# Down projection: block sums for the "made" weight pieces formed by a broadcast load and an accumulating DMA on the Pool queue instead of a Vector add

A Trainium2 kernel in raw Bass, reviewed for correctness before it was run.

## The reference

~~~python
import jax, jax.numpy as jnp
from jax import lax
import numpy as np
D_MODEL = 2048
BATCH = 1
SEQ = 256
DEPTH = 1
N_MEM = 256
MLA_HEADS = 16
QK_NOPE_DIM = 128
QK_ROPE_DIM = 64
V_HEAD_DIM = 128
KV_LORA_RANK = 512
QK_HEAD_DIM = QK_NOPE_DIM + QK_ROPE_DIM
SOFTMAX_SCALE = QK_HEAD_DIM ** -0.5
ROPE_THETA = 10000.0
Q_BLOCK = 128
LRU_WIDTH = D_MODEL
LRU_BLOCKS = 16
LRU_BLOCK_DIM = LRU_WIDTH // LRU_BLOCKS
LRU_CONV_WIDTH = 4
LRU_C = 8.0
X_HEADS = 4
X_HEAD_DIM = 128
D_FF = 5632
FFN_CONV_WIDTH = 3
EPS = 1e-6
Q_COLS = MLA_HEADS * QK_HEAD_DIM
IN_SIZES = (Q_COLS, KV_LORA_RANK, QK_ROPE_DIM, LRU_WIDTH, LRU_WIDTH, D_MODEL, D_MODEL)
IN_COLS = sum(IN_SIZES)
IN_SPLIT_IDX = tuple(int(v) for v in np.cumsum(IN_SIZES)[:-1])
kernel_name = "hybrid_mla_rglru_gated_merge_layer"
def rmsnorm(x, g):
    x32 = x.astype(jnp.float32)
    y = x32 * lax.rsqrt(jnp.mean(x32 * x32, axis=-1, keepdims=True) + EPS)
    return (y * g.astype(jnp.float32)).astype(x.dtype)
def rope_tables(positions):
    inv_freq = ROPE_THETA ** (-jnp.arange(0, QK_ROPE_DIM, 2, dtype=jnp.float32) / QK_ROPE_DIM)
    ang = positions.astype(jnp.float32)[..., None] * inv_freq
    return jnp.cos(ang), jnp.sin(ang)
def apply_rope(x, cos, sin):
    x32 = x.astype(jnp.float32)
    x1, x2 = jnp.split(x32, 2, axis=-1)
    out = jnp.concatenate([x1 * cos - x2 * sin, x2 * cos + x1 * sin], axis=-1)
    return out.astype(x.dtype)
def causal_dwconv(x, w, b):
    k_width = w.shape[0]
    s = x.shape[1]
    xp = jnp.pad(x, ((0, 0), (k_width - 1, 0), (0, 0)))
    acc = b
    for k in range(k_width):
        acc = acc + xp[:, k:k + s] * w[k]
    return acc
def mla_attention(q_in, ckv, k_rope, positions, g_ckv, w_ukv):
    b, s, _ = q_in.shape
    cos, sin = rope_tables(positions)
    q = q_in.reshape(b, s, MLA_HEADS, QK_HEAD_DIM)
    q_nope, q_rope = q[..., :QK_NOPE_DIM], q[..., QK_NOPE_DIM:]
    q_rope = apply_rope(q_rope, cos[:, :, None], sin[:, :, None])
    q = jnp.concatenate([q_nope, q_rope], axis=-1)
    k_rope = apply_rope(k_rope, cos, sin)
    kv = (rmsnorm(ckv, g_ckv) @ w_ukv).reshape(b, s, MLA_HEADS, QK_NOPE_DIM + V_HEAD_DIM)
    k_nope, v = kv[..., :QK_NOPE_DIM], kv[..., QK_NOPE_DIM:]
    k = jnp.concatenate([k_nope, jnp.broadcast_to(k_rope[:, :, None], (b, s, MLA_HEADS, QK_ROPE_DIM))], axis=-1)
    n_blocks = s // Q_BLOCK
    q_blocks = q.reshape(b, n_blocks, Q_BLOCK, MLA_HEADS, QK_HEAD_DIM).transpose(1, 0, 2, 3, 4)
    starts = jnp.arange(n_blocks, dtype=jnp.int32) * Q_BLOCK
    k_idx = jnp.arange(s, dtype=jnp.int32)
    def one_block(args):
        qb, start = args
        sc = jnp.einsum('bqhd,bkhd->bhqk', qb, k).astype(jnp.float32) * SOFTMAX_SCALE
        q_idx = start + jnp.arange(Q_BLOCK, dtype=jnp.int32)
        mask = q_idx[:, None] >= k_idx[None, :]
        p = jax.nn.softmax(jnp.where(mask, sc, -jnp.inf), axis=-1)
        return jnp.einsum('bhqk,bkhd->bqhd', p.astype(v.dtype), v)
    o = lax.map(one_block, (q_blocks, starts))
    return o.transpose(1, 0, 2, 3, 4).reshape(b, s, MLA_HEADS * V_HEAD_DIM)
def rg_lru(x, w_rg, b_rg, w_ig, b_ig, lam):
    b, s, w = x.shape
    xh = x.reshape(b, s, LRU_BLOCKS, LRU_BLOCK_DIM)
    r = jax.nn.sigmoid(jnp.einsum('bshi,hij->bshj', xh, w_rg) + b_rg).reshape(b, s, w)
    i = jax.nn.sigmoid(jnp.einsum('bshi,hij->bshj', xh, w_ig) + b_ig).reshape(b, s, w)
    log_a = -LRU_C * r.astype(jnp.float32) * jax.nn.softplus(-lam.astype(jnp.float32))
    a = jnp.exp(log_a)
    u = jnp.sqrt(-jnp.expm1(2.0 * log_a)) * (i * x).astype(jnp.float32)
    def combine(left, right):
        a1, b1 = left
        a2, b2 = right
        return a1 * a2, a2 * b1 + b2
    _, h = lax.associative_scan(combine, (a, u), axis=1)
    return h.astype(x.dtype)
def setup_inputs(seed: int = 0) -> dict:
    key = jax.random.key(seed)
    ks = jax.random.split(key, 32)
    f32 = jnp.float32
    def nrm(k, shape, fan_in):
        return jax.random.normal(k, shape, f32) * (fan_in ** -0.5)
    def gain(k, shape):
        return 1.0 + 0.05 * jax.random.normal(k, shape, f32)
    def bias(k, shape):
        return 0.01 * jax.random.normal(k, shape, f32)
    L = DEPTH
    x = jax.random.normal(ks[0], (BATCH, SEQ, D_MODEL), f32)
    mem = jax.random.normal(ks[1], (BATCH, N_MEM, D_MODEL), f32)
    offset = jax.random.randint(ks[2], (BATCH, 1), 0, 1024, dtype=jnp.int32)
    positions = offset + jnp.arange(SEQ, dtype=jnp.int32)[None, :]
    a0 = jax.random.uniform(ks[3], (L, LRU_WIDTH), f32, 0.9, 0.999)
    sig = a0 ** (1.0 / LRU_C)
    lru_lambda = jnp.log(sig) - jnp.log1p(-sig)
    return {
        "x": x,
        "mem": mem,
        "positions": positions,
        "g_pre_mix": gain(ks[4], (L, D_MODEL)),
        "g_post_mix": gain(ks[5], (L, D_MODEL)),
        "w_in": nrm(ks[6], (L, D_MODEL, IN_COLS), D_MODEL),
        "g_ckv": gain(ks[7], (L, KV_LORA_RANK)),
        "w_ukv": nrm(ks[8], (L, KV_LORA_RANK, MLA_HEADS * (QK_NOPE_DIM + V_HEAD_DIM)), KV_LORA_RANK),
        "w_o_mla": nrm(ks[9], (L, MLA_HEADS * V_HEAD_DIM, D_MODEL), MLA_HEADS * V_HEAD_DIM),
        "w_conv_lru": nrm(ks[10], (L, LRU_CONV_WIDTH, LRU_WIDTH), LRU_CONV_WIDTH),
        "b_conv_lru": bias(ks[11], (L, LRU_WIDTH)),
        "w_rg": nrm(ks[12], (L, LRU_BLOCKS, LRU_BLOCK_DIM, LRU_BLOCK_DIM), LRU_BLOCK_DIM),
        "b_rg": bias(ks[13], (L, LRU_BLOCKS, LRU_BLOCK_DIM)),
        "w_ig": nrm(ks[14], (L, LRU_BLOCKS, LRU_BLOCK_DIM, LRU_BLOCK_DIM), LRU_BLOCK_DIM),
        "b_ig": bias(ks[15], (L, LRU_BLOCKS, LRU_BLOCK_DIM)),
        "lru_lambda": lru_lambda,
        "w_o_lru": nrm(ks[16], (L, LRU_WIDTH, D_MODEL), LRU_WIDTH),
        "w_out": nrm(ks[17], (L, D_MODEL, D_MODEL), D_MODEL),
        "g_pre_x": gain(ks[18], (L, D_MODEL)),
        "g_post_x": gain(ks[19], (L, D_MODEL)),
        "g_mem": gain(ks[20], (L, D_MODEL)),
        "w_cq": nrm(ks[21], (L, D_MODEL, X_HEADS * X_HEAD_DIM), D_MODEL),
        "w_ck": nrm(ks[22], (L, D_MODEL, X_HEADS * X_HEAD_DIM), D_MODEL),
        "w_cv": nrm(ks[23], (L, D_MODEL, X_HEADS * X_HEAD_DIM), D_MODEL),
        "w_co": nrm(ks[24], (L, X_HEADS * X_HEAD_DIM, D_MODEL), X_HEADS * X_HEAD_DIM),
        "g_pre_ffn": gain(ks[25], (L, D_MODEL)),
        "g_post_ffn": gain(ks[26], (L, D_MODEL)),
        "w_up": nrm(ks[27], (L, D_MODEL, 2 * D_FF), D_MODEL),
        "w_fconv": nrm(ks[28], (L, FFN_CONV_WIDTH, 2 * D_FF), FFN_CONV_WIDTH),
        "b_fconv": bias(ks[29], (L, 2 * D_FF)),
        "w_down": nrm(ks[30], (L, D_FF, D_MODEL), D_FF),
    }
def reference(x, mem, positions, g_pre_mix, g_post_mix, w_in, g_ckv, w_ukv, w_o_mla,
              w_conv_lru, b_conv_lru, w_rg, b_rg, w_ig, b_ig, lru_lambda, w_o_lru, w_out,
              g_pre_x, g_post_x, g_mem, w_cq, w_ck, w_cv, w_co,
              g_pre_ffn, g_post_ffn, w_up, w_fconv, b_fconv, w_down):
    b, s, _ = x.shape
    m = mem.shape[1]
    for l in range(DEPTH):
        h = rmsnorm(x, g_pre_mix[l])
        proj = h @ w_in[l]
        q_in, ckv, k_rope, lru_x, lru_y, gate_mla, gate_lru = jnp.split(proj, IN_SPLIT_IDX, axis=-1)
        o_mla = mla_attention(q_in, ckv, k_rope, positions, g_ckv[l], w_ukv[l]) @ w_o_mla[l]
        xc = causal_dwconv(lru_x, w_conv_lru[l], b_conv_lru[l])
        hr = rg_lru(xc, w_rg[l], b_rg[l], w_ig[l], b_ig[l], lru_lambda[l])
        o_lru = (hr * jax.nn.gelu(lru_y, approximate=True)) @ w_o_lru[l]
        merged = jax.nn.sigmoid(gate_mla) * o_mla + jax.nn.sigmoid(gate_lru) * o_lru
        x = x + rmsnorm(merged @ w_out[l], g_post_mix[l])
        h = rmsnorm(x, g_pre_x[l])
        mn = rmsnorm(mem, g_mem[l])
        cq = (h @ w_cq[l]).reshape(b, s, X_HEADS, X_HEAD_DIM)
        ck = (mn @ w_ck[l]).reshape(b, m, X_HEADS, X_HEAD_DIM)
        cv = (mn @ w_cv[l]).reshape(b, m, X_HEADS, X_HEAD_DIM)
        sc = jnp.einsum('bshd,bmhd->bhsm', cq, ck).astype(jnp.float32) * (X_HEAD_DIM ** -0.5)
        p = jax.nn.softmax(sc, axis=-1).astype(cv.dtype)
        co = jnp.einsum('bhsm,bmhd->bshd', p, cv).reshape(b, s, X_HEADS * X_HEAD_DIM)
        x = x + rmsnorm(co @ w_co[l], g_post_x[l])
        h = rmsnorm(x, g_pre_ffn[l])
        up = causal_dwconv(h @ w_up[l], w_fconv[l], b_fconv[l])
        gate, val = jnp.split(up, 2, axis=-1)
        x = x + rmsnorm((jax.nn.gelu(gate, approximate=True) * val) @ w_down[l], g_post_ffn[l])
    return x
_drawn_inputs = setup_inputs
def setup_inputs(seed=0):
    import zlib
    import numpy as np
    out = dict(_drawn_inputs(seed))
    spreads = {}
    factors = {'b_rg': 36.962, 'b_ig': 8.0, 'b_fconv': 8.0}
    for name, (base, spread) in spreads.items():
        noise = np.random.default_rng([zlib.crc32(name.encode()), seed]).standard_normal(out[name].shape)
        drawn = base * np.exp(spread * noise) if base else spread * noise
        out[name] = __import__('jax').numpy.asarray(drawn.astype(out[name].dtype))
    for name, factor in factors.items():
        out[name] = (out[name] * factor).astype(out[name].dtype)
    return out
~~~

## The kernel before

This version passed the check below.

Parts that the change does not touch are left out, as marked.

~~~python
from contextlib import ExitStack
import concourse.bass as bass
from concourse import mybir
F32 = mybir.dt.float32
F32R = mybir.dt.float32r
I32 = mybir.dt.int32
ALU = mybir.AluOpType
ACT = mybir.ActivationFunctionType
AX = mybir.AxisListType.X
P = 128
D = 2048
T = 256
KT = D // P
HEADS, NOPE, ROPE = 16, 128, 64
QH = NOPE + ROPE
RANK = 512
RT = RANK // P
XH = 4
DFF = 5632
FT = DFF // P
GROUPS = [(0, 16), (16, 16), (32, 12)]
EPS = 1e-6
SLOTS = 4
LEAD = 2
OFF_CKV = HEADS * QH
OFF_LX = OFF_CKV + RANK + ROPE
OFF_LY = OFF_LX + D
OFF_GM = OFF_LY + D
OFF_GL = OFF_GM + D
X_GROUPS = [(0, 1), (1, 1), (2, 2), (4, 2), (6, 2), (8, 2), (10, 2), (12, 4)]
X_GROUP = [n for n, (_, count) in enumerate(X_GROUPS) for _ in range(count)]
CKV_BANKS = [3, 7]
H_PAIRS = [(0, 1), (0, 6), (1, 0), (1, 1), (1, 2), (1, 4), (1, 5), (1, 6)]
# ... lines 34 to 36 left out
TWO_PI = (6.28125, 0.0019350051879882812, 3.019916050561733e-07)
MAGIC = 12582912.0
PI = 3.141592653589793
SCALE = QH ** -0.5
TERMS = [(0, 0), (1, 0), (0, 1)]
XSCALE = 128 ** -0.5
Q_ORDER = [1, 2, 0]
DN_HALF = [("plain", 0), ("plain", 2), ("first", 1), ("made", 1), ("first", 3), ("made", 3),
           ("plain", 4), ("first", 5), ("made", 5), ("first", 7), ("made", 7), ("plain", 6)]
NEG = -1e30
G_PRE_MIX, G_POST_MIX, G_PRE_X, G_POST_X, G_MEM, G_PRE_FFN, G_POST_FFN, B_CONV = range(0, 128, 16)
W_CONV, B_RG, B_IG, LAM, G_CKV = 128, 192, 208, 224, 240
W_F, B_F = 256, 640
class Phase:
    def __init__(self, after, trips, ends, crosses=True, made=()):
        self.trips, self.ends, self.n = trips, ends, len(ends)
        self.p0 = after.p_end if after else 0
# ... lines 54 to 74 left out
    def g(self, i, off):
        return i * self.steps + self.g0 + off
    def landed(self, i, c):
        at = self.p0 + c
        skipped = sum(q < at and q % SLOTS == at % SLOTS for q in self.made)
        return i * (16 * self.n // SLOTS) + 16 * (at // SLOTS + 1 - skipped)
class Tally:
    def __init__(self, eng, sem):
        self.eng, self.sem, self.n, self.off = eng, sem, 0, 0
    def mark(self, ins):
        ins.then_inc(self.sem, 1)
        self.n += 1
        return ins
    def now(self):
        return self.off + self.n
    def wait(self):
        self.eng.wait_ge(self.sem, self.now())
    def link(self, ins):
        self.mark(ins)
        self.wait()
PH_A = Phase(None, 1, [0] * 7 + [1])
PH_Q0 = Phase(PH_A, 1, [0, 0, 0, 3])
PH_UKV = Phase(PH_Q0, 2, [4] * 4)
PH_Q = Phase(PH_UKV, HEADS // 2 - 1, [0, 0, 0, 3])
PH_GM = Phase(PH_Q, 2, [0, 0, 0, 2] * 2, crosses=False)
PH_OM = Phase(PH_GM, 2, [0, 0, 0, 2] * 2, crosses=False)
PH_LRU = Phase(PH_OM, 8, [0, 2, 0, 2])
PH_OL = Phase(PH_LRU, 4, [0, 0, 0, 2] * 2, crosses=False)
PH_WO = Phase(PH_OL, 4, [0] * 4)
PH_CK = Phase(PH_WO, 1, [0, 2, 0, 2])
PH_CQ = Phase(PH_CK, 1, [0, 2, 0, 2])
PH_CV = Phase(PH_CQ, 1, [0, 2, 0, 2])
PH_CO = Phase(PH_CV, 1, [0] * 4)
PH_UP, PH_DN, _last = [], [], PH_CO
for _first, _count in GROUPS:
    PH_UP.append(Phase(_last, _count // 2, [0, 2, 0, 2]))
    if _count % 16 == 0:
        PH_DN.append(Phase(PH_UP[-1], 1, [0] * 24, made=[c for c in range(24) if DN_HALF[c % 12][0] == "made"]))
    else:
        PH_DN.append(Phase(PH_UP[-1], _count // 4, [0] * 4))
    _last = PH_DN[-1]
PIECES = _last.p_end
def build(nc, a, out):
    def w3(ap):
        return ap.rearrange("(k p) c -> p k c", p=P)
    w_in, w_ukv, w_om, w_ol, w_out = (w3(a[n][0]) for n in ("w_in", "w_ukv", "w_o_mla", "w_o_lru", "w_out"))
    w_ck, w_cv, w_cq, w_co = (w3(a[n][0]) for n in ("w_ck", "w_cv", "w_cq", "w_co"))
    w_up, w_dn = w3(a["w_up"][0]), w3(a["w_down"][0])
    w_rg = a["w_rg"][0].rearrange("b i j -> i b j")
    w_ig = a["w_ig"][0].rearrange("b i j -> i b j")
    x_tok = a["x"][0].rearrange("(m p) d -> p m d", p=P)
    mem_tok = a["mem"][0].rearrange("(m p) d -> p m d", p=P)
    mem_cols = a["mem_cols"].rearrange("p (k t) -> p k t", k=KT)
    out_tok = out[0].rearrange("(m p) d -> p m d", p=P)
    with ExitStack() as ctx:
        def sb(name, shape, dt=F32):
            return ctx.enter_context(nc.sbuf_tensor(name, shape, dt))
        def sem(name):
            return ctx.enter_context(nc.semaphore(name))
# ... lines 134 to 152 left out
        ps = ctx.enter_context(nc.psum_tensor("ps", [P, 8, 512], F32))
# ... lines 154 to 160 left out
        x3_kept = nc.dram_tensor("x3_kept", (P, 2, D), F32, kind="Internal").ap()
        g_row, sq_junk = raw[:, 2, :], raw[:, 3, :]
        LAST = [slice(D - 512 + h * T, D - 512 + (h + 1) * T) for h in range(2)]
# ... lines 164 to 168 left out
        HT = [scr[:, n * 512:(n + 1) * 512].rearrange("p (k t) -> p k t", k=2) for n in range(2)]
        KRAW, KR, COS, SIN = s(4), s(5), s(6), s(7)
        PR = [scr[:, 384 * e:384 * e + 384] for e in range(2)]
        PT = [scr[:, 2048 + 384 * e:2048 + 384 * e + 384] for e in range(2)]
        QRAW, QROPE, ROTT = s(11), s(12), s(13)
        QN = [s(14), s(15)]
        VC = scr[:, 768:1280].rearrange("p (m e d) -> p m e d", m=2, e=2)
        KC = [cur[:, e * T:(e + 1) * T] for e in range(2)]
        GW = cur[:, :].rearrange("p (g e j) -> p g e j", g=2, e=2)
        XR, XC, RG, IG = ([s(n), s(n + 1)] for n in (0, 2, 4, 6))
        TH, SQT, RC, YY = ([s(n), s(n + 1)] for n in (8, 10, 12, 14))
        OLG = [s(0, 2), s(2, 2)]
        CVT = scr[:, 0:4 * T].rearrange("p (m d) -> p m d", m=2)
        CKT = [s(12 + j) for j in range(4)]
        RR = s(11)
# ... lines 184 to 187 left out
        CQ = [big_b[:, j, :] for j in range(XH)]
        XP = [big_b[:, n:n + 2, :] for n in (4, 6, 8, 10)]
        UR, UC = [s(0), s(1), s(4), s(5)], [s(2), s(3), s(6), s(7)]
        HID = [s(12), s(13)]
        FORM = s(8, 2)
# ... lines 193 to 220 left out
            sem(n) for n in ("conv_done", "gates_mm", "gates_act", "lru_t", "lru_root", "lru_a", "lru_scan",
                             "y_act", "hrg", "hrg_hi", "hrg_lo"))
        lru_rc = sem("lru_rc")
        merged_out, m_turned, m_hi, m_lo = sem("merged_out"), sem("m_turned"), sem("m_hi"), sem("m_lo")
        mem_sq, mem_cols_in, mem_hi, mem_lo, mem_diag_made, mem_row_mm, mem_row_out = (
            sem(n) for n in ("mem_sq", "mem_cols_in", "mem_hi", "mem_lo", "mem_diag_made", "mem_row_mm", "mem_row_out"))
        rms_ready = sem("rms_ready")
        g_mix_in, wo_mm, wo_sq, wo_gain = (sem(n) for n in ("g_mix_in", "wo_mm", "wo_sq", "wo_gain"))
        x2_out, x2_sq, x2_scale, x2_turned, x2_hi, x2_lo = (
            sem(n) for n in ("x2_out", "x2_sq", "x2_scale", "x2_turned", "x2_hi", "x2_lo"))
        g_x_in, co_mm, co_sq, co_gain, diag_made = (sem(n) for n in ("g_x_in", "co_mm", "co_sq", "co_gain", "diag_made"))
        x3_turned, x3_hi, x3_lo, x3_sq, x3_half, co_part, rr_mm = (
            sem(n) for n in ("x3_turned", "x3_hi", "x3_lo", "x3_sq", "x3_half", "co_part", "rr_mm"))
        x3_out = [sem(f"x3_out{m}") for m in range(2)]
        up_ready, up_bias, up_conv, gelu_done, hid_out, hid_hi, hid_lo = (
            sem(n) for n in ("up_ready", "up_bias", "up_conv", "gelu_done", "hid_out", "hid_hi", "hid_lo"))
        dn_done, y_out, g_in = sem("dn_done"), sem("y_out"), sem("g_in")
        x3_spilled, x3_back = sem("x3_spilled"), sem("x3_back")
        fm_raw, fm_hi, fm_lo, sums_made, q1_out, dn_out = (
            sem(n) for n in ("fm_raw", "fm_hi", "fm_lo", "sums_made", "q1_out", "dn_out"))
        fin_sq, fin_out, y_half, y_part, y_gain, fin_scale, fin_diag, fin_mm, fin_first = (
            sem(n) for n in ("fin_sq", "fin_out", "y_half", "y_part", "y_gain", "fin_scale", "fin_diag", "fin_mm", "fin_first"))
        def wo_ready(eng, n):
            if n % 4 == 3:
                eng.wait_ge(gemm_step, PH_WO.g0 + 8 * (n // 4 + 1))
            else:
                eng.wait_ge(wo_mm, 3 * (n // 4) + n % 4 + 1)
        def co_ready(eng, n):
            if n == 7:
                eng.wait_ge(gemm_step, PH_CO.g_end)
            else:
                eng.wait_ge(co_mm, n + 1)
        def wo_cols(n):
            return n // 2 % 2, slice((n // 4) * 1024 + (n % 2) * 512, (n // 4) * 1024 + (n % 2 + 1) * 512)
        def quarter(b):
            return slice(b * 512, (b + 1) * 512)
        half = RANK + ROPE
        def dn_sums(n, c):
            return 8 * n + 4 * (c // 12) + [e for e in DN_HALF if e[0] == "made"].index(DN_HALF[c % 12])
        def dn_plain_bank(h, m, b):
# ... lines 261 to 267 left out
        def load_half(eng, c, k):
            eng.dma_start(raw[:, c, k * half:(k + 1) * half], w_in[:, 2 * c + k, OFF_CKV:OFF_LX]).then_inc(
                landed[c] if k else first_in[c], 16)
        def xst(h, n):
# ... lines 272 to 297 left out
        def _(sp):
            def piece(ph, i, c, k, cols, src):
                if not isinstance(i, int) or ph.p(i, c) >= SLOTS:
                    sp.wait_ge(lo_done, ph.p(i, c) - SLOTS + 1)
                slot = (ph.p0 + c) % SLOTS
                dst = raw[:, slot, 0:k * cols].rearrange("p (k c) -> p k c", k=k)
                sp.dma_start(dst, src).then_inc(landed[slot], 16)
            def wide(ph, i, c, w, col):
                h = KT // 2
# ... lines 307 to 333 left out
            load_cols(sp, 7)
            sp.dma_start(pos_i[:, :], a["angles"]).then_inc(pos_in, 16)
            first_cols(6)
            first_cols(7)
# ... lines 338 to 340 left out
            for c in range(1, 4):
                q_col(PH_Q0, 0, c, 0)
            sp.dma_start(par[:, KT:6 * P], a["tables"][:, KT:6 * P]).then_inc(par_in, 16)
            def ukv(i):
                for c in range(4):
# ... lines 346 to 369 left out
                k, c0 = 2 * (p % 8), (p // 8) * 1024
                piece(PH_WO, p // 4, p % 4, 2, 1024, w_out[:, k:k + 2, c0:c0 + 1024])
            plain(PH_CK, w_ck)
            plain(PH_CQ, w_cq)
            plain(PH_CV, w_cv)
            for c in range(4):
                piece(PH_CO, 0, c, 1, D, w_co[:, c:c + 1, :])
            for (f0, fn), up, dn in zip(GROUPS, PH_UP, PH_DN):
                def up_cols(i):
                    for c in range(4):
                        wide(up, i, c, w_up, i * T + f0 * P + (0 if c < 2 else DFF))
                rounds(sp, up, up_cols)
                def dn_rows(i):
                    for c in range(4):
                        piece(dn, i, c, 1, D, w_dn[:, bass.ds(i * 4 + f0 + c, 1), :])
                if fn == 16:
                    for c in range(24):
                        kind, pair = DN_HALF[c % 12]
                        if kind != "made":
                            k, c0 = f0 + 2 * pair, (c // 12) * 1024
                            piece(dn, 0, c, 2, 1024, w_dn[:, k:k + 2, c0:c0 + 1024])
                else:
                    rounds(sp, dn, dn_rows)
            sp.wait_ge(lo_done, PIECES)
            sp.dma_start(g_row, a["g_post_ffn"].to_broadcast([P, D])).then_inc(g_in, 16)
            def store(m, cols, count):
                sp.wait_ge(fin_out, count)
                sp.dma_start(out_tok[:, m, cols], out_sb[:, m, cols]).then_inc(out_stored, 16)
            for b in range(4):
                store(0, quarter(b), b + 1)
            for b in range(1, 4):
                store(1, quarter(b), 4 + b)
            sp.wait_ge(out_stored, 16 * 9)
        @block.tensor
        def _(pe):
            last_in = {}
            def enter(ph, banks):
                need = max([last_in[b] + 1 for n, b in enumerate(banks)
# ... lines 408 to 415 left out
            def arrive(ph, i, c):
                pe.wait_ge(lo_done, ph.p(i, c) + 1)
            def feature_tile(ph, i, c, j, bank, slot, lhs, k0, kn, src, first, last, note):
                for k in range(kn):
# ... lines 420 to 428 left out
            def token_tile(ph, bank, m, rhs, k0, kn, src, first, last, note):
# ... lines 430 to 439 left out
                if note:
                    mm.then_inc(gemm_step, 1)
            def wtile(slot, part, kn, k, c0, cn=P):
                return wsp[:, slot, part, 0:2048 // kn * kn].rearrange("p (k c) -> p k c", k=kn)[:, k, c0:c0 + cn]
            def wide_piece(ph, i, c, src, ready=None, paced=False, skip=0):
# ... lines 445 to 500 left out
            for c in range(8):
                slot = c % SLOTS
                wv = [wsp[:, slot, part, 0:2 * half].rearrange("p (k c) -> p k c", k=2) for part in range(2)]
                for k in range(2):
# ... lines 505 to 511 left out
                    if c < SLOTS:
                        pe.matmul(ps[:, 4, 0:2 * T], wv[0][:, k, half - P:half], x, start=first, stop=False)
                        for m in range(2):
                            for low in range(2):
                                pe.matmul(ps[:, CKV_BANKS[m], :], x[:, low * T + m * P:low * T + (m + 1) * P], wv[0][:, k, 0:RANK],
                                          start=(first and low == 0), stop=False)
                        pe.wait_ge(lo_done if k else first_lo, c + 1)
                        pe.matmul(ps[:, 4, 0:T], wv[1][:, k, half - P:half], x[:, 0:T], start=False, stop=False)
                        for m in range(2):
# ... lines 521 to 795 left out
            for n, ((f0, fn), up, dn) in enumerate(zip(GROUPS, PH_UP, PH_DN)):
                enter(up, [0, 1, 2, 3])
                if n:
                    pe.wait_ge(dn_out, 16 * n - 4)
                def up_round(i, first=False):
                    def x3_ready(k):
# ... lines 802 to 831 left out
                def dn_half(h):
# ... lines 833 to 836 left out
                    def block(k, m):
                        return lambda low: hsp[:, k, low * T + m * P:low * T + (m + 1) * P]
                    def form(pair, f):
                        return lambda low: forms[:, pair // 2, f, low, :]
                    for at in range(12):
# ... lines 842 to 845 left out
                        if kind == "plain":
                            pe.wait_ge(hid_lo, f0 + k1 + 1)
                        if at == 0 and h == 1:
                            pe.wait_ge(dn_out, 16 * n + 4)
                        if kind == "first":
                            pe.wait_ge(hid_lo, f0 + k1 + 1)
                            pe.wait_ge(fm_lo, 4 * n + pair // 2 + 1)
                        if at == 2 and 2 * n + h:
                            pe.wait_ge(dn_out, 16 * n + 8 * h)
                        if kind == "plain" and at == 0:
                            for m in range(2):
# ... lines 857 to 887 left out
                def dn_mm(c, k, m, b, first, last):
                    return rows_mm(4 * m + b, hsp, k, m, c, quarter(b), first, last)
                pe.wait_ge(dn_out, 16 * n)
                for k in range(fn - 4):
                    i, c = k // 4, k % 4
                    arrive(dn, i, c)
                    pe.wait_ge(hid_lo, f0 + k + 1)
                    for m in (1, 0):
                        if k == 0 and m == 0:
# ... lines 897 to 901 left out
                for cs in ((0,), (1,), (2, 3)):
                    for c in cs:
                        arrive(dn, i, c)
                        pe.wait_ge(hid_lo, f0 + last_ks[c] + 1)
                    for b in range(4):
                        for c in cs:
# ... lines 908 to 929 left out
        def _(act):
# ... lines 931 to 933 left out
            def hi(ph, i, c):
# ... lines 935 to 941 left out
                elif not isinstance(i, int) or ph.g(i, 0) > 0:
                    act.wait_ge(gemm_step, ph.g(i, 0))
                act.wait_ge(landed[p0 % SLOTS], ph.landed(i, c))
                n = piece_size(ph, i, c)
                act.activation(wsp[:, p0 % SLOTS, 0, 0:n], raw[:, p0 % SLOTS, 0:n], ACT.Copy).then_inc(hi_done, 1)
            def cross(ph, i, j, slot=None, bank=None, scaled=None, scale=1.0):
                slot = j % 4 if slot is None else slot
# ... lines 949 to 968 left out
            def half_high(c, k):
                act.wait_ge(landed[c] if k else first_in[c], 16)
                cols = slice(k * half, (k + 1) * half)
                act.activation(wsp[:, c, 0, cols], raw[:, c, cols], ACT.Copy).then_inc(hi_done if k else first_hi, 1)
            half_high(0, 0)
            act.wait_ge(x_in[0], 16)
# ... lines 975 to 1289 left out
            for n, ((f0, fn), up, dn) in enumerate(zip(GROUPS, PH_UP, PH_DN)):
# ... lines 1291 to 1349 left out
                def q1_keep(h):
# ... lines 1351 to 1353 left out
                    kept = y_tok[:, 0, 1024 * h + 512:1024 * h + 1024] if n == 0 else Q1_KEPT
                    act.activation(kept, ps[:, 4 * (1 - h), :], ACT.Copy).then_inc(q1_out, 1)
                def dn_round(i):
                    for c in range(4):
# ... lines 1358 to 1370 left out
                else:
                    rounds(act, dn, dn_round, last_apart=True)
            act.wait_ge(lo_done, PIECES)
            act.activation(st[:, 95:96], ones[:, 0:1], ACT.Sqrt)
            def y_square(m, cols, at):
# ... lines 1376 to 1408 left out
        def _(dve):
            own = Tally(dve, dve_self)
            def lo(ph, i, c):
# ... lines 1412 to 1416 left out
                dve.tensor_tensor(wsp[:, slot, 1, 0:n], raw[:, slot, 0:n], wsp[:, slot, 0, 0:n].bitcast(F32),
                                  ALU.subtract).then_inc(lo_done, 1)
            def add(ph, i, j, dst, slot=None, bank=None):
                slot = j % 4 if slot is None else slot
# ... lines 1421 to 1452 left out
            def half_low(c, k):
                dve.wait_ge(hi_done if k else first_hi, c + 1)
                cols = slice(k * half, (k + 1) * half)
                dve.tensor_tensor(wsp[:, c, 1, cols], raw[:, c, cols], wsp[:, c, 0, cols].bitcast(F32),
                                  ALU.subtract).then_inc(lo_done if k else first_lo, 1)
            dve.wait_ge(x_in[0], 16)
            own.link(dve.tensor_scalar(hsp[:, 0, 0:T], big_b[:, 0, :], g_x[:, 0:1], None, ALU.mult))
# ... lines 1460 to 1500 left out
            for to in (0, 64):
                own.mark(dve.tensor_tensor(KRAW[to:to + 64, :], ps[64:P, 4, 0:T], cr[64:P, 3, :], ALU.add))
            own.wait()
            for m in range(2):
                dve.wait_ge(ckv_sq, m + 1)
# ... lines 1506 to 1568 left out
            def attention(u, ph, i, between, per=0):
# ... lines 1570 to 1573 left out
                for e in range(2):
                    dve.wait_ge(scores_done, u * 2 + e + 1)
                    for q in range(2):
                        cols = slice(P * q, P * q + P * (q + 1))
                        own.mark(dve.scalar_tensor_tensor(out=PR[e][:, cols], in0=ps[:, 3 + e, cols], scalar=nst[:, 3, 16 + q:17 + q],
                                                          in1=mask[:, cols], op0=ALU.mult, op1=ALU.add))
                    own.wait()
                    own.mark(dve.tensor_reduce(st[:, 8 + 2 * e:9 + 2 * e], PR[e][:, 0:P], AX, ALU.max))
                    own.link(dve.tensor_reduce(st[:, 9 + 2 * e:10 + 2 * e], PR[e][:, P:3 * P], AX, ALU.max))
# ... lines 1583 to 1629 left out
            for i in range(PH_OM.trips):
                for c in range(8):
                    n = H_PAIRS.index((i, c)) if (i, c) in H_PAIRS else None
                    if n is not None:
                        hs = hsp[:, 2 * n:2 * n + 2, :].bitcast(F32)
                        own.link(dve.tensor_tensor(HT[n % 2], hs[:, :, 0:T], hs[:, :, T:2 * T], ALU.add))
                        own.mark(dve.tensor_tensor(HT[n % 2][:, 0, :], HT[n % 2][:, 0, :], X_ROW, ALU.mult))
                        own.wait()
                        dve.tensor_tensor(HT[n % 2][:, 1, :], HT[n % 2][:, 1, :], X_ROW, ALU.mult).then_inc(h_scaled, 1)
                    lo(PH_OM, i, c + LEAD)
# ... lines 1640 to 1755 left out
            for c in range(4):
# ... lines 1757 to 1766 left out
                if c % 2:
                    for e in range(2):
                        own.mark(add(PH_CK, 0, c - 1 + e, CKT[c - 1 + e]))
                    own.wait()
                    for e in range(2):
                        if c == 1:
# ... lines 1773 to 1840 left out
            def co_norm(m):
# ... lines 1842 to 1848 left out
                else:
# ... lines 1850 to 1853 left out
                    own.mark(dve.scalar_tensor_tensor(out=vh, in0=nst[:, 2, 7:8], scalar=-0.5 / D, in1=vh, op0=ALU.mult, op1=ALU.add))
                    own.wait()
                dve.wait_ge(root_ready, 6 + m)
                own.link(dve.reciprocal(r0, root_))
# ... lines 1858 to 1886 left out
            for part in range(2):
                cols = slice(part * 1024, part * 1024 + 1024)
                dve.wait_ge(hi_done, PH_UP[0].p(0, 2) + 1)
                ins = dve.tensor_tensor(wsp[:, 2, 1, cols], raw[:, 2, cols], wsp[:, 2, 0, cols].bitcast(F32), ALU.subtract)
                if part:
                    ins.then_inc(lo_done, 1)
                else:
                    x3_low(range(12, KT))
            def form_low(n, pair):
                dve.wait_ge(fm_hi, pair + (4 * n + 1))
                f = forms[:, bass.ds(pair, 1), :, :, :].rearrange("p a f h t -> p (a f) h t")
                dve.tensor_tensor(f[:, :, 1, :], FORM.rearrange("p (f t) -> p f t", f=4), f[:, :, 0, :].bitcast(F32),
                                  ALU.subtract).then_inc(fm_lo, 1)
            for n, ((f0, fn), up, dn) in enumerate(zip(GROUPS, PH_UP, PH_DN)):
                n0 = own.n
                def up_round(i, first=False, formed=None):
# ... lines 1903 to 1905 left out
                    def unit(v):
# ... lines 1907 to 1909 left out
                        for e in range(2):
                            m = i * 2 + f0 + e + v * FT
                            dve.wait_ge(up_bias, i * 4 + 2 * f0 + 2 * v + e + 1)
                            buf, src = UC[2 * v + e], UR[2 * v + e]
                            own.mark(dve.scalar_tensor_tensor(out=buf[:, 1:T], in0=src[:, 0:T - 1], scalar=col(W_F + P, m),
# ... lines 1915 to 1947 left out
                    unit(1)
                    for e in range(2):
                        dve.wait_ge(hid_hi, i * 2 + f0 + e + 1)
                        m = hsp[:, bass.ds(i * 2 + e, 1), :].rearrange("p a t -> p (a t)")
                        dve.tensor_tensor(m[:, T:2 * T], HID[e], m[:, 0:T].bitcast(F32), ALU.subtract).then_inc(hid_lo, 1)
                    assert own.n == base[0] + 4
                base = [own.n]
                if fn == 16:
                    up_round(0, first=(n == 0))
                    up_round(1)
                    with dve.Fori(1, up.trips // 2) as r:
                        up_round(r * 2, formed=r - 1)
                        up_round(r * 2 + 1)
                else:
                    rounds(dve, up, up_round)
                own.n, own.off = base[0] + 4 * up.trips, 0
                def raw_blocks(c, at, count=1):
                    return raw[:, (dn.p0 + c) % SLOTS, at * 512:(at + count) * 512]
                def sums_two(c):
                    dve.wait_ge(lo_done, dn.p(0, c) + 2 - SLOTS)
                    dve.wait_ge(landed[(dn.p0 + c) % SLOTS], dn.landed(0, c))
                    b12 = raw_blocks(c, 0).rearrange("p (a t) -> p a t", a=1).to_broadcast([P, 2, 512])
                    own.mark(dve.tensor_tensor(raw_blocks(c + 1, 0, 2).rearrange("p (a t) -> p a t", a=2), b12,
                                               raw_blocks(c, 1, 2).rearrange("p (a t) -> p a t", a=2), ALU.add))
                def sums_rest(c):
                    own.wait()
                    own.link(dve.tensor_tensor(raw_blocks(c + 1, 2), raw_blocks(c + 1, 0), raw_blocks(c, 2), ALU.add))
                    dve.tensor_tensor(raw_blocks(c + 1, 3), raw_blocks(c + 1, 2), raw_blocks(c, 3), ALU.add).then_inc(sums_made, 1)
                def first_low(c):
                    slot = (dn.p0 + c) % SLOTS
                    dve.wait_ge(hi_done, dn.p(0, c) + 1)
                    dve.tensor_tensor(wsp[:, slot, 1, 512:2048], raw[:, slot, 512:2048], wsp[:, slot, 0, 512:2048].bitcast(F32),
                                      ALU.subtract).then_inc(lo_done, 1)
                def y_at(h, m, b):
                    return y_tok[:, m, 1024 * h + 512 * b:1024 * h + 512 * b + 512]
                def products_out(h):
                    _, q6, q7, q5 = (ps[:, 4 * (1 - h) + b, :] for b in range(4))
                    done = 16 * n + 8 * h
                    dve.wait_ge(gemm_step, dn.g(0, dn.used[12 * h + 10]))
                    dve.wait_ge(q1_out, 2 * n + h + 1)
                    if n == 0:
                        v, w, q1 = V_SUM, y_at(h, 1, 1), y_at(h, 0, 1)
                    else:
                        v, w, q1 = V_SUM, W_SUM, Q1_KEPT
                    dve.tensor_tensor(v, q1, q6, ALU.add).then_inc(dn_out, 1)
                    if n:
                        own.mark(dve.tensor_tensor(y_at(h, 0, 1), y_at(h, 0, 1), q1, ALU.add))
                    dve.wait_ge(dn_out, done + 1)
                    dve.tensor_tensor(w, v, q7, ALU.add).then_inc(dn_out, 1)
                    if n == 0:
                        dve.tensor_tensor(y_at(h, 0, 0), q5, v, ALU.subtract).then_inc(dn_out, 1)
                        dve.wait_ge(dn_out, done + 2)
                        dve.tensor_tensor(y_at(h, 1, 0), q5, w, ALU.subtract).then_inc(dn_out, 1)
                    else:
                        for m in range(2):
                            dve.tensor_tensor(y_at(h, m, 0), y_at(h, m, 0), q5, ALU.add).then_inc(dn_out, 1)
                        dve.wait_ge(dn_out, done + 2)
                        own.mark(dve.tensor_tensor(y_at(h, 1, 1), y_at(h, 1, 1), w, ALU.add))
                        for m, sub in enumerate((v, w)):
                            dve.wait_ge(dn_out, done + 3 + m)
                            own.mark(dve.tensor_tensor(y_at(h, m, 0), y_at(h, m, 0), sub, ALU.subtract))
                def plain_out(h):
                    dve.wait_ge(dn_out, 16 * n + 8 * h + 4)
                    if n:
                        own.wait()
                    for at, (m, b) in enumerate([(0, 0), (0, 1), (1, 0), (1, 1)]):
                        if at == 3:
                            dve.wait_ge(gemm_step, dn.g(0, dn.used[12 * h + 11]))
                        else:
                            dve.wait_ge(dn_done, 6 * n + 3 * h + at + 1)
                        y = y_at(h, m, b)
                        dve.tensor_tensor(y, y, ps[:, dn_plain_bank(h, m, b), :], ALU.add).then_inc(dn_out, 1)
                if fn == 16:
                    form_low(n, 3)
                    for c in range(LEAD, 24 + LEAD):
                        kinds = ["plain" if at >= 24 else DN_HALF[at % 12][0] for at in range(c, c + 2)]
                        if c == LEAD:
                            sums_two(c)
                            sums_rest(c)
                        if kinds[1] == "first":
                            sums_two(c + 1)
                        if c == 15:
                            plain_out(0)
                        if kinds[0] == "first":
                            first_low(c)
                        else:
                            lo(dn, 0, c)
                        if kinds[1] == "first":
                            sums_rest(c + 1)
                        if c in (13, 25):
                            products_out(c // 24)
                        if c == 25:
                            plain_out(1)
                    continue
                def dn_y(m, b):
                    dve.wait_ge(dn_done, 6 * n + 4 * m + b + 1)
                    y, src = y_tok[:, m, b * 512:(b + 1) * 512], ps[:, 4 * m + b, :]
                    dve.tensor_tensor(y, y, src, ALU.add).then_inc(y_out, 1)
                with dve.Fori(0, dn.trips - 1) as i:
# ... lines 2047 to 2067 left out
            def y_norm(nv, total):
# ... lines 2069 to 2071 left out
                own.link(dve.tensor_scalar(nv, total, -0.5 / D, -0.5 * EPS, ALU.mult, ALU.add))
            dve.wait_ge(lo_done, PIECES)
            dn_y(0, 0)
            dn_y(0, 1)
# ... lines 2076 to 2114 left out
            dve.wait_ge(fin_scale, 1)
            own.wait()
            for b in range(1, 4):
                fin(1, quarter(b))
            fin(1, slice(T, 2 * T))
        @block.gpsimd
        def _(pool):
# ... lines 2122 to 2124 left out
            pool.memset(ones[:, :], 1.0).then_inc(consts_made, 1)
            own.wait()
            pool.affine_select(out=ident[:, :], in_=ident[:, :], compare_op=ALU.not_equal, fill=1.0, base=0,
                               pattern=[[-1, P]], channel_multiplier=1).then_inc(consts_made, 1)
# ... lines 2129 to 2165 left out
                    own.mark(pool.tensor_tensor(SQT[e], SQT[e], RC[e], ALU.mult))
                    own.link(pool.tensor_scalar(RC[e], RC[e], 2.0, -1.0, ALU.mult, ALU.add))
                    pool.tensor_tensor(SQT[e], SQT[e], IG[e], ALU.mult).then_inc(lru_a, 1)
                assert own.n == n0 + 6
            rounds(pool, PH_LRU, lru, first_apart=True)
            y_mult(PH_LRU.trips - 1)
            own.n, own.off = n0 + 6 * PH_LRU.trips, 0
            def form_sums(n, pair):
                pool.wait_ge(hid_out, pair * 4 + 16 * n + 4)
                if not isinstance(pair, int) or 4 * n + pair:
                    pool.wait_ge(fm_lo, pair + 4 * n)
                f7_f5, f6, f3 = (FORM[:, a * P:b * P] for a, b in ((0, 2), (2, 3), (3, 4)))
                both = scr[:, 12 * T:14 * T].rearrange("p (e t) -> p e t", e=2)
                own.link(pool.tensor_tensor(f7_f5.rearrange("p (e t) -> p e t", e=2), both[:, 0, :].rearrange("p (e t) -> p e t", e=2),
                                            both[:, :, P:2 * P], ALU.subtract))
                own.link(pool.tensor_tensor(f6, FORM[:, P:2 * P], A11, ALU.subtract))
                pool.tensor_tensor(f3, f6, A12, ALU.add).then_inc(fm_raw, 1)
            n0 = own.n
            for n, ((f0, fn), up) in enumerate(zip(GROUPS, PH_UP)):
                def up_round(i):
                    for e in range(2):
                        done = i * 2 + f0 + e
                        pool.wait_ge(gelu_done, done + 1)
                        pool.wait_ge(up_conv, i * 4 + 2 * f0 + 2 + e + 1)
                        if not isinstance(i, int) or f0:
                            pool.wait_ge(hid_lo, i * 2 + f0)
                        pool.tensor_tensor(HID[e], UC[e], UC[2 + e], ALU.mult).then_inc(hid_out, 1)
                def up_pair(r):
                    own.n, own.off = n0 + 8 * n, r * 2
                    up_round(r * 2)
                    up_round(r * 2 + 1)
                    form_sums(n, r)
                if fn == 16:
                    up_pair(0)
                    with pool.Fori(1, up.trips // 2) as r:
                        up_pair(r)
                else:
                    rounds(pool, up, up_round)
NAMES = ["x", "mem", "g_post_mix", "w_in", "w_ukv", "w_o_mla", "w_rg", "w_ig", "w_o_lru", "w_out",
         "g_post_x", "w_cq", "w_ck", "w_cv", "w_co", "g_post_ffn", "w_up", "w_down"]
TABLES = [(G_PRE_MIX, "g_pre_mix"), (G_PRE_X, "g_pre_x"), (G_MEM, "g_mem"), (G_PRE_FFN, "g_pre_ffn"), (B_CONV, "b_conv_lru"),
          (W_CONV, "w_conv_lru"), (B_RG, "b_rg"), (B_IG, "b_ig"), (LAM, "lru_lambda"), (G_CKV, "g_ckv"), (B_F, "b_fconv")]
def kernel(**inputs):
    import numpy as np
    import concourse.bacc as bacc
    from concourse.bass_utils import run_bass_kernel_spmd
    nc = bacc.Bacc("TRN2", target_bir_lowering=False, num_devices=1, dynamic_dma_scratch_size=1024)
    arrays = {name: np.ascontiguousarray(inputs[name]) for name in NAMES}
    freq = np.float32(10000.0) ** (-np.arange(0, ROPE, 2, dtype=np.float32) / np.float32(ROPE))
    freq = freq.astype(np.float32)
    tables = np.zeros((P, 6 * P), np.float32)
    for at, name in TABLES:
        cols = np.asarray(inputs[name][0]).reshape(-1, P).T
        tables[:, at:at + cols.shape[1]] = cols
    for n in range(3):
# ... lines 2221 to 2229 left out
    aps = {name: nc.dram_tensor(f"in_{name}", v.shape, mybir.dt.from_np(v.dtype), kind="ExternalInput").ap()
           for name, v in arrays.items()}
    out = nc.dram_tensor("out", (1, T, D), F32, kind="ExternalOutput").ap()
# ... lines 2233 to 2236 left out
~~~

## The change

In the two 16-row FFN groups, each "made" piece holds four sums of the 512-column blocks of the "first" piece before it. The change takes the first two sums off the Vector engine. SP loads block 0 twice into the made slot with a broadcast source, and Pool then issues an SBUF-to-SBUF DMA with `accum_op=ALU.add` that adds blocks 1 and 2. Vector keeps the two dependent sums and waits on a new semaphore `two_sums`, while `landed` goes back to counting every piece.

~~~diff
--- before.py
+++ after.py
@@ -108,9 +108,9 @@
 PH_UP, PH_DN, _last = [], [], PH_CO
 for _first, _count in GROUPS:
     PH_UP.append(Phase(_last, _count // 2, [0, 2, 0, 2]))
     if _count % 16 == 0:
-        PH_DN.append(Phase(PH_UP[-1], 1, [0] * 24, made=[c for c in range(24) if DN_HALF[c % 12][0] == "made"]))
+        PH_DN.append(Phase(PH_UP[-1], 1, [0] * 24))
     else:
         PH_DN.append(Phase(PH_UP[-1], _count // 4, [0] * 4))
     _last = PH_DN[-1]
 PIECES = _last.p_end
@@ -235,10 +235,10 @@
         up_ready, up_bias, up_conv, gelu_done, hid_out, hid_hi, hid_lo = (
             sem(n) for n in ("up_ready", "up_bias", "up_conv", "gelu_done", "hid_out", "hid_hi", "hid_lo"))
         dn_done, y_out, g_in = sem("dn_done"), sem("y_out"), sem("g_in")
         x3_spilled, x3_back = sem("x3_spilled"), sem("x3_back")
-        fm_raw, fm_hi, fm_lo, sums_made, q1_out, dn_out = (
-            sem(n) for n in ("fm_raw", "fm_hi", "fm_lo", "sums_made", "q1_out", "dn_out"))
+        two_sums, fm_raw, fm_hi, fm_lo, sums_made, q1_out, dn_out = (
+            sem(n) for n in ("two_sums", "fm_raw", "fm_hi", "fm_lo", "sums_made", "q1_out", "dn_out"))
         fin_sq, fin_out, y_half, y_part, y_gain, fin_scale, fin_diag, fin_mm, fin_first = (
             sem(n) for n in ("fin_sq", "fin_out", "y_half", "y_part", "y_gain", "fin_scale", "fin_diag", "fin_mm", "fin_first"))
         def wo_ready(eng, n):
             if n % 4 == 3:
@@ -384,10 +384,15 @@
                         piece(dn, i, c, 1, D, w_dn[:, bass.ds(i * 4 + f0 + c, 1), :])
                 if fn == 16:
                     for c in range(24):
                         kind, pair = DN_HALF[c % 12]
-                        if kind != "made":
-                            k, c0 = f0 + 2 * pair, (c // 12) * 1024
+                        k, c0 = f0 + 2 * pair, (c // 12) * 1024
+                        if kind == "made":
+                            slot = (dn.p0 + c) % SLOTS
+                            sp.wait_ge(lo_done, dn.p(0, c) - SLOTS + 1)
+                            sp.dma_start(raw[:, slot, 0:1024].rearrange("p (a t) -> p a t", a=2),
+                                         w_dn[:, k:k + 1, c0:c0 + 512].to_broadcast([P, 2, 512])).then_inc(landed[slot], 16)
+                        else:
                             piece(dn, 0, c, 2, 1024, w_dn[:, k:k + 2, c0:c0 + 1024])
                 else:
                     rounds(sp, dn, dn_rows)
             sp.wait_ge(lo_done, PIECES)
@@ -1962,16 +1967,11 @@
                     rounds(dve, up, up_round)
                 own.n, own.off = base[0] + 4 * up.trips, 0
                 def raw_blocks(c, at, count=1):
                     return raw[:, (dn.p0 + c) % SLOTS, at * 512:(at + count) * 512]
-                def sums_two(c):
+                def sums_rest(c):
                     dve.wait_ge(lo_done, dn.p(0, c) + 2 - SLOTS)
-                    dve.wait_ge(landed[(dn.p0 + c) % SLOTS], dn.landed(0, c))
-                    b12 = raw_blocks(c, 0).rearrange("p (a t) -> p a t", a=1).to_broadcast([P, 2, 512])
-                    own.mark(dve.tensor_tensor(raw_blocks(c + 1, 0, 2).rearrange("p (a t) -> p a t", a=2), b12,
-                                               raw_blocks(c, 1, 2).rearrange("p (a t) -> p a t", a=2), ALU.add))
-                def sums_rest(c):
-                    own.wait()
+                    dve.wait_ge(two_sums, 16 * dn_sums(n, c + 1) + 16)
                     own.link(dve.tensor_tensor(raw_blocks(c + 1, 2), raw_blocks(c + 1, 0), raw_blocks(c, 2), ALU.add))
                     dve.tensor_tensor(raw_blocks(c + 1, 3), raw_blocks(c + 1, 2), raw_blocks(c, 3), ALU.add).then_inc(sums_made, 1)
                 def first_low(c):
                     slot = (dn.p0 + c) % SLOTS
@@ -2021,12 +2021,9 @@
                     form_low(n, 3)
                     for c in range(LEAD, 24 + LEAD):
                         kinds = ["plain" if at >= 24 else DN_HALF[at % 12][0] for at in range(c, c + 2)]
                         if c == LEAD:
-                            sums_two(c)
                             sums_rest(c)
-                        if kinds[1] == "first":
-                            sums_two(c + 1)
                         if c == 15:
                             plain_out(0)
                         if kinds[0] == "first":
                             first_low(c)
@@ -2180,9 +2177,14 @@
                                             both[:, :, P:2 * P], ALU.subtract))
                 own.link(pool.tensor_tensor(f6, FORM[:, P:2 * P], A11, ALU.subtract))
                 pool.tensor_tensor(f3, f6, A12, ALU.add).then_inc(fm_raw, 1)
             n0 = own.n
-            for n, ((f0, fn), up) in enumerate(zip(GROUPS, PH_UP)):
+            def two_blocks(dn, n, c):
+                slots = [(dn.p0 + at) % SLOTS for at in (c, c + 1)]
+                for at in (c, c + 1):
+                    pool.wait_ge(landed[(dn.p0 + at) % SLOTS], dn.landed(0, at))
+                pool.dma_start(raw[:, slots[1], 0:1024], raw[:, slots[0], 512:1536], accum_op=ALU.add).then_inc(two_sums, 16)
+            for n, ((f0, fn), up, dn) in enumerate(zip(GROUPS, PH_UP, PH_DN)):
                 def up_round(i):
                     for e in range(2):
                         done = i * 2 + f0 + e
                         pool.wait_ge(gelu_done, done + 1)
@@ -2198,8 +2200,11 @@
                 if fn == 16:
                     up_pair(0)
                     with pool.Fori(1, up.trips // 2) as r:
                         up_pair(r)
+                    for c in range(24):
+                        if DN_HALF[c % 12][0] == "first":
+                            two_blocks(dn, n, c)
                 else:
                     rounds(pool, up, up_round)
 NAMES = ["x", "mem", "g_post_mix", "w_in", "w_ukv", "w_o_mla", "w_rg", "w_ig", "w_o_lru", "w_out",
          "g_post_x", "w_cq", "w_ck", "w_cv", "w_co", "g_post_ffn", "w_up", "w_down"]
~~~

## The check

The check is the build for the chip, then a run in the instruction-level simulator with its race detector on. The run must end, and the outputs must be finite and agree with the reference within bounds. The ways it can end:

A. it passes
B. a data race: two accesses to the same memory (SBUF, PSUM or DRAM) that nothing orders, a PSUM bank conflict among them
C. a semaphore race: a wait that different increments can meet, or an increment or clear that is not ordered with a wait and can change what the wait sees
D. deadlock or hang: instructions wait on each other for ever, whether the build finds the cycle, the simulator stops, or the run times out
E. NaN or inf turns up in an output or on the way
F. wrong values: finite, but they differ from the reference by more than the check allows
G. a read of memory that was never written or still holds another tile's data, or an access out of bounds
H. the build refuses the kernel: no space, an operand or instruction that the hardware rules do not allow, or a check of the builder such as low-precision accumulation
I. the chip stops the program with an error

## The review, before the run

**Values.** A piece lies as (k, 1024), so its blocks are b0=(k0, left), b1=(k0, right), b2=(k1, left), b3=(k1, right). The broadcast load puts b0, b0 into columns 0:1024, with `k = f0 + 2 * pair` taken from the same pair. The accumulate adds `raw[:, slots[0], 512:1536]`, which is b1, b2. The results b0+b1 and b0+b2 match the old `sums_two`, in fp32 as the subtractions on `raw` imply. Safe.

**`landed` counts.** Made pieces now add 16 to `landed[slot]`, and with no `made` list `skipped` is 0. Every slot use therefore counts once, and 24 is a multiple of `SLOTS`. The Scalar path for made pieces is not shown. It could not have waited on the old `landed` value, which nothing would have reached, so it must use `sums_made`. Safe unless hidden code reads `dn.made`.

**Slot reuse.** SP loads made piece c after `lo_done` covers piece c-4. For 8 and 20, c-4 is itself a "first" piece. `sums_rest(c)` runs before `first_low(c)` on Vector and after the `two_sums` wait. If that wait means what it should, `lo_done` covers the DMA's read. Scalar reads the made slot after `sums_made`. Safe on that condition.

**Dropped `landed` wait on Vector.** `sums_rest` now learns that the first piece landed only through `two_sums`, since Pool waited for `landed` before issuing. Safe on the same condition.

**Deadlock.** Pool reaches `two_blocks` after all four `form_sums` of the group. It waits only on loads that need earlier `lo_done` values. Its next-group work is not needed by this down phase. No cycle found.

**Descriptors and build.** The row is 4 KiB on 128 partitions, issued from Pool, where accumulation is allowed. `dynamic_dma_scratch_size=1024` is small, but about 8 data rows per engine should fit. A small risk remains.

**`two_sums`, the place that deserves the least trust.** Pool issues eight DMAs per group, all incrementing this one semaphore. Vector waits for `16 * dn_sums(n, c + 1) + 16`. The totals agree, so the question is whether two of these DMAs can be in flight at once.

- `two_blocks(2)` needs pieces 2 and 3 landed. `two_blocks(4)` needs pieces 4 and 5.
- SP loads piece 4 after lo of piece 0, and piece 5 after lo of piece 1. Both lows run in the lead of the up phase (`LEAD = 2`), before Vector's `sums_rest(2)`.
- Pool does not wait on `two_sums` between them. The DMA for 4 can therefore be issued while the DMA for 2 is still running.
- In group 0 Vector waits for 16. Any 16 of the 32 possible increments meet that, including increments from the DMA for 4.

The same holds for 7 and 9. Piece 10 needs lo of 6, which Vector issues before `sums_rest(7)`. It also holds for 14/16 and 19/21. By contrast, 4 to 7 is ordered, because piece 8 needs lo of 4, which follows `sums_rest(4)`.

The Trainium skill's "DMA: Bandwidth & Descriptors" page says each participating engine adds its own completion count, that DMAs on one queue are not ordered by completion, and that each in-flight slot needs its own semaphore. The kernel follows this elsewhere: `landed[slot]` is one per slot, and `load_half` splits `first_in[c]` from `landed[c]`. Here Vector could read columns 0:1024 of the made piece before its accumulate has landed. Two alternating semaphores, or a Pool wait on the previous sum, would close it.

The remaining doubt is whether the detector treats DMAs of one Pool queue as completing in order. If it does, the run passes with unchanged arithmetic.

Chances: A 0.22, B 0.08, C 0.57, D 0.03, E 0.01, F 0.02, G 0.01, H 0.05, I 0.01.

Forecast: C

## The result

The version failed with a semaphore race.

~~~text
SemaphoreRace: DVE (I-10755) waits for semaphore $230 two_sums >= 16, which can be met by Pool (I-11965) (incremented it to 16) and also by Pool (I-11968) (incremented it to 32): on hardware the wait may pass after either.
~~~

## The repair

A later version passed the same check. Against the failing version:

~~~diff
--- before.py
+++ after.py
@@ -229,21 +229,22 @@
         x2_out, x2_sq, x2_scale, x2_turned, x2_hi, x2_lo = (
             sem(n) for n in ("x2_out", "x2_sq", "x2_scale", "x2_turned", "x2_hi", "x2_lo"))
         g_x_in, co_mm, co_sq, co_gain, diag_made = (sem(n) for n in ("g_x_in", "co_mm", "co_sq", "co_gain", "diag_made"))
         x3_turned, x3_hi, x3_lo, x3_sq, x3_half, co_part, rr_mm = (
             sem(n) for n in ("x3_turned", "x3_hi", "x3_lo", "x3_sq", "x3_half", "co_part", "rr_mm"))
         x3_out = [sem(f"x3_out{m}") for m in range(2)]
         up_ready, up_bias, up_conv, gelu_done, hid_out, hid_hi, hid_lo = (
             sem(n) for n in ("up_ready", "up_bias", "up_conv", "gelu_done", "hid_out", "hid_hi", "hid_lo"))
         dn_done, y_out, g_in = sem("dn_done"), sem("y_out"), sem("g_in")
+        two_sums = [sem(f"two_sums{e}") for e in range(2)]
         x3_spilled, x3_back = sem("x3_spilled"), sem("x3_back")
-        two_sums, fm_raw, fm_hi, fm_lo, sums_made, q1_out, dn_out = (
-            sem(n) for n in ("two_sums", "fm_raw", "fm_hi", "fm_lo", "sums_made", "q1_out", "dn_out"))
+        fm_raw, fm_hi, fm_lo, sums_made, q1_out, dn_out = (
+            sem(n) for n in ("fm_raw", "fm_hi", "fm_lo", "sums_made", "q1_out", "dn_out"))
         fin_sq, fin_out, y_half, y_part, y_gain, fin_scale, fin_diag, fin_mm, fin_first = (
             sem(n) for n in ("fin_sq", "fin_out", "y_half", "y_part", "y_gain", "fin_scale", "fin_diag", "fin_mm", "fin_first"))
         def wo_ready(eng, n):
             if n % 4 == 3:
                 eng.wait_ge(gemm_step, PH_WO.g0 + 8 * (n // 4 + 1))
             else:
                 eng.wait_ge(wo_mm, 3 * (n // 4) + n % 4 + 1)
         def co_ready(eng, n):
             if n == 7:
@@ -1964,19 +1965,19 @@
                         up_round(r * 2, formed=r - 1)
                         up_round(r * 2 + 1)
                 else:
                     rounds(dve, up, up_round)
                 own.n, own.off = base[0] + 4 * up.trips, 0
                 def raw_blocks(c, at, count=1):
                     return raw[:, (dn.p0 + c) % SLOTS, at * 512:(at + count) * 512]
                 def sums_rest(c):
                     dve.wait_ge(lo_done, dn.p(0, c) + 2 - SLOTS)
-                    dve.wait_ge(two_sums, 16 * dn_sums(n, c + 1) + 16)
+                    dve.wait_ge(two_sums[dn_sums(n, c + 1) % 2], 16 * (dn_sums(n, c + 1) // 2) + 16)
                     own.link(dve.tensor_tensor(raw_blocks(c + 1, 2), raw_blocks(c + 1, 0), raw_blocks(c, 2), ALU.add))
                     dve.tensor_tensor(raw_blocks(c + 1, 3), raw_blocks(c + 1, 2), raw_blocks(c, 3), ALU.add).then_inc(sums_made, 1)
                 def first_low(c):
                     slot = (dn.p0 + c) % SLOTS
                     dve.wait_ge(hi_done, dn.p(0, c) + 1)
                     dve.tensor_tensor(wsp[:, slot, 1, 512:2048], raw[:, slot, 512:2048], wsp[:, slot, 0, 512:2048].bitcast(F32),
                                       ALU.subtract).then_inc(lo_done, 1)
                 def y_at(h, m, b):
                     return y_tok[:, m, 1024 * h + 512 * b:1024 * h + 512 * b + 512]
@@ -2176,19 +2177,19 @@
                 own.link(pool.tensor_tensor(f7_f5.rearrange("p (e t) -> p e t", e=2), both[:, 0, :].rearrange("p (e t) -> p e t", e=2),
                                             both[:, :, P:2 * P], ALU.subtract))
                 own.link(pool.tensor_tensor(f6, FORM[:, P:2 * P], A11, ALU.subtract))
                 pool.tensor_tensor(f3, f6, A12, ALU.add).then_inc(fm_raw, 1)
             n0 = own.n
             def two_blocks(dn, n, c):
                 slots = [(dn.p0 + at) % SLOTS for at in (c, c + 1)]
                 for at in (c, c + 1):
                     pool.wait_ge(landed[(dn.p0 + at) % SLOTS], dn.landed(0, at))
-                pool.dma_start(raw[:, slots[1], 0:1024], raw[:, slots[0], 512:1536], accum_op=ALU.add).then_inc(two_sums, 16)
+                pool.dma_start(raw[:, slots[1], 0:1024], raw[:, slots[0], 512:1536], accum_op=ALU.add).then_inc(two_sums[dn_sums(n, c + 1) % 2], 16)
             for n, ((f0, fn), up, dn) in enumerate(zip(GROUPS, PH_UP, PH_DN)):
                 def up_round(i):
                     for e in range(2):
                         done = i * 2 + f0 + e
                         pool.wait_ge(gelu_done, done + 1)
                         pool.wait_ge(up_conv, i * 4 + 2 * f0 + 2 + e + 1)
                         if not isinstance(i, int) or f0:
                             pool.wait_ge(hid_lo, i * 2 + f0)
                         pool.tensor_tensor(HID[e], UC[e], UC[2 + e], ALU.mult).then_inc(hid_out, 1)
~~~

## Why

**The fault.** Every accumulating DMA increments one semaphore: `pool.dma_start(raw[:, slots[1], 0:1024], raw[:, slots[0], 512:1536], accum_op=ALU.add).then_inc(two_sums, 16)`. Vector picks out one of them by count: `dve.wait_ge(two_sums, 16 * dn_sums(n, c + 1) + 16)`. That identifies a DMA only if the next one cannot add to the semaphore before the counted one has landed in full. For the DMAs at c = 2 and c = 4, nothing orders it so.

**How the message comes about.** A threshold of 16 needs `dn_sums` equal to 0. That is group 0, made piece 3, so the waiter is the first `sums_rest`, with c = 2. Increments to 16 and to 32 are those of the first and second Pool DMAs, from `two_blocks` at c = 2 and c = 4.

The second DMA waits only for `landed` of pieces 4 and 5. SP loads a piece once `lo_done` reaches `ph.p(i, c) - SLOTS + 1`, so pieces 4 and 5 need the lows of pieces 0 and 1. Vector's loop starts at `LEAD` = 2, so those two lows were issued before it, ahead of `sums_rest(2)`. Pool never waits on `two_sums`. Both DMAs can therefore be in flight while Vector waits for 16, and either can complete that count.

By the same counting, 7 and 9 share the fault. Piece 10 needs the low of piece 6, which Vector issues before `sums_rest(7)`. So do 14 and 16 (low of 13) and 19 and 21 (low of 18). The tool named only the first pair.

**The repair.** `two_sums` becomes a list of two semaphores. The increment goes to `two_sums[dn_sums(n, c + 1) % 2]`, and the wait uses the same index with `16 * (dn_sums(n, c + 1) // 2) + 16`. Neighbouring DMAs no longer touch the same semaphore. Two DMAs of equal parity are ordered by lines that were already there:

- 2 then 7: piece 8 needs the low of 4, and `first_low(4)` follows `sums_rest(4)`, which follows `sums_rest(2)`.
- 4 then 9: piece 10 needs the low of 6, issued after `sums_rest(4)`.
- 7 then 14, and 9 then 16: pieces 15 and 17 need the lows of 11 and 13, both after `sums_rest(9)`.
- 14 then 19, and 16 then 21: pieces 20 and 22 need the lows of 16 and 18, both after `sums_rest(16)`.

The next group's DMAs come later still, since its pieces need lows beyond these. So at each wait only that DMA's own increments can complete the count. This is a cure and not a silenced check: DMAs may still overlap, but each wait now means that its own sum has landed.

The shortened tuple of names that begins with `fm_raw` only removes the old declaration. The broadcast load, the accumulate and the `landed` counts stay as they were, and the repaired version passed with them.

**Not settled.** No run shows wrong values from the failing version, since the check stopped at the race. A Pool wait on the previous sum before each DMA should also remove the race at the price of overlap; not run.

## On a chip

It could do harm on a chip as well, since the Trainium skill's "DMA: Bandwidth & Descriptors" page reports that with two DMAs in flight on one semaphore a wait passed early on trn2 and some partitions were read stale. Here `sums_rest` could then read b0 where b0+b1 belongs, and the down projection would get wrong block sums without an error. The harm rests on that page and the code; no chip run of this kernel is shown.

## The review in hindsight

The review was right in both cause and letter. The deciding step was asking what gates the second DMA: "SP loads piece 4 after lo of piece 0, and piece 5 after lo of piece 1", followed by "Pool does not wait on `two_sums` between them". From there, "Any 16 of the 32 possible increments meet that, including increments from the DMA for 4" is the tool's message in other words.

Its remaining doubt about `two_sums`, whether the detector takes DMAs of one Pool queue as completing in order, is answered by the run: it does not.

One gap is small. The review offered "Two alternating semaphores" as a cure but checked the order only for 4 to 7. Alternation is sound only if 2 to 7, 4 to 9 and the later pairs of equal parity are ordered too. The `lo_done` waits on the piece loads show that they are, and the repaired version passed.

## What to carry to other kernels

When work moves from a compute engine to DMAs, look at every semaphore that counts several of them. For each wait, find the line that keeps the next DMA from being issued before that wait has passed or the DMAs it counts have landed; issuing both from one queue is not such a line. If k DMAs can be in flight and each wait has to tell one of them from the others, rotate over at least k semaphores, then check that two DMAs on the same one are ordered, as here through the waiter.
